# A change to a kernel

A Trainium2 kernel in raw Bass. Each change is traced through the code before it is run; then its result is given, and at the end why.

## The inputs

From the reference program:

~~~python
D_MODEL = 1024
BATCH = 1
SEQ = 1024
DEPTH = 1
ATT_HEADS = 8
ATT_HEAD_DIM = 64
ATT_WIDTH = ATT_HEADS * ATT_HEAD_DIM
Q_BLOCK = 128
FORGET_BIAS_CENTER = 2.0
GM_GROUPS = 4
GM_GROUP_DIM = 128
GM_WIDTH = GM_GROUPS * GM_GROUP_DIM
GM_CHUNK = 128
PEER_HEADS = 8
PEER_KEY_DIM = 256
PEER_HALF = PEER_KEY_DIM // 2
N_KEYS = 128
N_EXPERTS = N_KEYS * N_KEYS
PEER_TOPK = 16
PEER_TOK_BLOCK = 128
IN_COLS = 3 * ATT_WIDTH + ATT_HEADS + 2 * GM_WIDTH + 2 * D_MODEL
SPLIT_POINTS = (ATT_WIDTH, 2 * ATT_WIDTH, 3 * ATT_WIDTH, 3 * ATT_WIDTH + ATT_HEADS,
                3 * ATT_WIDTH + ATT_HEADS + 2 * GM_WIDTH,
                3 * ATT_WIDTH + ATT_HEADS + 2 * GM_WIDTH + D_MODEL)
EPS = 1e-6
kernel_name = "fox_gmlp_peer_adaln_hybrid"
_drawn_inputs = setup_inputs
def setup_inputs(seed: int = 0) -> dict:
    key = jax.random.key(seed)
    ks = jax.random.split(key, 20)
    nrm = jax.random.normal
    L, D = DEPTH, D_MODEL
    return {
        "x": nrm(ks[0], (BATCH, SEQ, D), jnp.float32),
        "c": nrm(ks[1], (BATCH, D), jnp.float32),
        "w_mod": nrm(ks[2], (L, D, 6 * D), jnp.float32) * (0.5 * D ** -0.5),
        "b_mod": nrm(ks[3], (L, 6 * D), jnp.float32) * 0.02,
        "norm1_g": 1.0 + 0.05 * nrm(ks[4], (L, D), jnp.float32),
        "w_in": nrm(ks[5], (L, D, IN_COLS), jnp.float32) * D ** -0.5,
        "b_forget": FORGET_BIAS_CENTER + 0.5 * nrm(ks[6], (L, ATT_HEADS), jnp.float32),
        "ln_v_g": 1.0 + 0.05 * nrm(ks[7], (L, GM_WIDTH), jnp.float32),
        "w_spatial": nrm(ks[8], (L, GM_GROUPS, GM_CHUNK, GM_CHUNK), jnp.float32) * GM_CHUNK ** -0.5,
        "b_spatial": 1.0 + 0.1 * nrm(ks[9], (L, GM_GROUPS, GM_CHUNK), jnp.float32),
        "w_branch_a": nrm(ks[10], (L, ATT_WIDTH, D), jnp.float32) * ATT_WIDTH ** -0.5,
        "w_branch_b": nrm(ks[11], (L, GM_WIDTH, D), jnp.float32) * GM_WIDTH ** -0.5,
        "w_out": nrm(ks[12], (L, D, D), jnp.float32) * D ** -0.5,
        "norm2_g": 1.0 + 0.05 * nrm(ks[13], (L, D), jnp.float32),
        "w_query": nrm(ks[14], (L, D, PEER_HEADS * PEER_KEY_DIM), jnp.float32) * D ** -0.5,
        "sub_keys": nrm(ks[15], (L, PEER_HEADS, 2, N_KEYS, PEER_HALF), jnp.float32) * PEER_HALF ** -0.5,
        "expert_u": nrm(ks[16], (L, N_EXPERTS, D), jnp.float32) * D ** -0.5,
        "expert_v": nrm(ks[17], (L, N_EXPERTS, D), jnp.float32) * PEER_HEADS ** -0.5,
        "final_g": 1.0 + 0.05 * nrm(ks[18], (D,), jnp.float32),
    }
def setup_inputs(seed=0):
    import zlib
    import numpy as np
    out = dict(_drawn_inputs(seed))
    spreads = {}
    factors = {'b_mod': 3.358,
     'norm1_g': 4.522,
     'b_forget': 2.716,
     'ln_v_g': 8.0,
     'b_spatial': 4.318,
     'norm2_g': 14.066}
    for name, (base, spread) in spreads.items():
        noise = np.random.default_rng([zlib.crc32(name.encode()), seed]).standard_normal(out[name].shape)
        drawn = base * np.exp(spread * noise) if base else spread * noise
        out[name] = __import__('jax').numpy.asarray(drawn.astype(out[name].dtype))
    for name, factor in factors.items():
        out[name] = (out[name] * factor).astype(out[name].dtype)
    return out
~~~

## The kernel

This version passes the check below. Parts that the changes do not touch are left out, as marked.

~~~python
from contextlib import ExitStack
import concourse.bass as bass
from concourse import mybir
F32 = mybir.dt.float32
F32R = mybir.dt.float32r
BF16 = mybir.dt.bfloat16
F16 = mybir.dt.float16
U32 = mybir.dt.uint32
ALU = mybir.AluOpType
ACT = mybir.ActivationFunctionType
AX = mybir.AxisListType
P = 128
D = 1024
SEQ = 1024
KD = D // P
TT = SEQ // P
HALF = 512
NH, DH = 8, 64
AW = NH * DH
GG, GD = 4, 128
GW = GG * GD
PH, TOPK, NKEYS = 8, 16, 128
PHALF = 128
NEXP = NKEYS * NKEYS
EPS = 1e-6
CW = 256
# ... lines 27 to 31 left out
DENSE = SEQ - GATHERED * P
HD = DENSE // 2
# ... lines 34 to 41 left out
        self.nc, self.ctx, self.kept = nc, ctx, KEEP
        self.early, self.early_sems = ExitStack(), []
        self.second, self.second_sems = ExitStack(), []
        self.psum = ctx.enter_context(nc.psum_tensor("psum", [P, 8, HALF], F32))
        self.bank = [self.psum[:, n, :] for n in range(8)]
    def sem(self, name, lasting=False):
        stack, sems = {False: (self.early, self.early_sems), RETRIEVE: (self.second, self.second_sems)}.get(lasting, (None, None))
        s = (stack or self.ctx).enter_context(self.nc.semaphore(name))
        if stack:
            sems.append(s)
        return s
# ... lines 53 to 74 left out
    def at(self, name, kb, shape, dt=F32):
        return self.nc.alloc_sbuf_tensor_at(name, shape, dt, offset=BASE + int(kb * KB))
# ... lines 77 to 86 left out
        self.hi = core.at(name + "_hi", kb_hi, shape, F32R)
        self.lo = core.at(name + "_lo", kb_lo, shape, F32R)
class Part:
    def __init__(self, halves, at):
        self.hi, self.lo = halves.hi[:, at], halves.lo[:, at]
# ... lines 92 to 94 left out
    def __init__(self, core, tag, raw, hi, lo, cw=CW, free=4, lasting=False):
# ... lines 96 to 103 left out
    def load(self, sp, s, i, parts, ahead=False):
# ... lines 105 to 124 left out
    def channels_unit(self, nc, pe, bank, s, nb, x, half, unit, kbs=range(KD), xk=0):
# ... lines 126 to 141 left out
    cols = slice(first * KD, end * KD)
# ... lines 143 to 151 left out
        self.squares = core.at(f"{tag}_squares", kb_squares, [P, D])
        self.tmp = [core.at(f"{tag}_tmp{k}", kb_tmp + 2 * k, [P, HALF]) for k in range(4)]
        self.ss, self.root, self.rstd = (core.at(f"{tag}_s{k}", kb_sums + k / 8, [P, TT]) for k in range(3))
# ... lines 155 to 164 left out
        at = slice(half * TT // 2, (half + 1) * TT // 2)
        nc.scalar.activation(self.root[:, at], self.ss[:, at], ACT.Sqrt).then_inc(self.root_done, 1)
    def invert(self, nc, dve, half):
        at = slice(half * TT // 2, (half + 1) * TT // 2)
# ... lines 169 to 185 left out
        self.nc, self.core, self.t, self.ring, self.sk, self.w_query, self.sub_keys, self.h = nc, core, t, ring, sk, w_query, sub_keys, h
        self.sk_t = core.at("rt_sk_t", 144, [P, 2 * PH, NKEYS])
        self.sk_in, self.sk_turned, self.sc_copied = (core.sem(f"rt_{n}", RETRIEVE) for n in ("sk_in", "sk_turned", "sc_copied"))
    def sync(self, sp):
        self.ring.load(sp, 0, 0, [(0, self.w_query[0, :, 0:CW])], ahead=True)
        for n in range(2):
            sp.dma_start(self.sk[:, n * PH:(n + 1) * PH, :], self.sub_keys[0, n * PH // 2:(n + 1) * PH // 2].rearrange(
                "h p k d -> k (h p) d")).then_inc(self.sk_in, 16)
# ... lines 194 to 222 left out
        self.nc, self.core, self.t, self.begin = nc, core, t, begin
# ... lines 224 to 229 left out
        self.first = Halves(core, "mg_first", 112, 116, [P, 4, CW])
# ... lines 231 to 236 left out
        self.g1, self.scaled, self.squares = (core.at(f"ro_{n}", 84 + 4 * k, [P, D]) for k, n in enumerate(("g1", "scaled", "squares")))
        self.tmp = [core.at(f"ro_tmp{k}", 184 + 4 * k, [P, KD, P]) for k in range(2)]
        self.ss, self.root, self.rstd = (core.at(f"ro_s{k}", 192 + k / 8, [P, TT]) for k in range(3))
# ... lines 240 to 242 left out
        self.units = [(0, b, half, side) for side in (1, 0) for b in range(2) for half in (1, 0)] + [
            (c, b, half, side) for c in range(1, self.NC) for b in range(2) for half in range(2) for side in range(2)]
# ... lines 245 to 248 left out
        self.x2_done, self.squared, self.averaged, self.rooted, self.xn_done, self.turned, self.affine, self.halved = (
            core.sem(f"ro_{n}") for n in ("x2_done", "squared", "averaged", "rooted", "xn_done", "turned", "affine", "halved"))
# ... lines 251 to 256 left out
        cols = slice(c * CW, (c + 1) * CW)
# ... lines 258 to 275 left out
        at = self.out_columns(c) * CW
# ... lines 277 to 384 left out
    def weigh(self, dve, n):
        nc = self.nc
        c, b, half, side = self.units[n]
        to, k = slice(half * HALF, (half + 1) * HALF), 2 * half
        own, other = (4, 2 * b + half) if c == 0 else (k, k + 1)
        dve.wait_ge(self.products, n + 1)
        dve.wait_ge(self.gate_open, 2 * c + b + 1)
        if n == 2:
            dve.wait_ge(self.attended, self.ATTENDED)
        nc.vector.tensor_tensor(self.part[other if side else own][:], self.core.bank[self.bank(n)], self.gate[b][:, side, to],
                                ALU.mult).then_inc(self.evicted, 1)
        if side == (c > 0):
            dve.drain()
            nc.vector.tensor_tensor(self.part[own][:], self.part[own][:], self.part[other][:], ALU.add)
            dve.drain()
            split(nc, self.m.hi[:, 2 * c + b, to], self.m.lo[:, 2 * c + b, to], self.part[own][:]).then_inc(self.gate_used, 1)
            if c == 0:
                dve.drain()
# ... lines 403 to 443 left out
        c, b, half, side = self.units[n]
# ... lines 445 to 454 left out
        ops = [(a[:, k0 + k, b * P:(b + 1) * P], v[k]) for a, v in ((w.lo, hi), (w.hi, lo), (w.hi, hi)) for k in range(4)]
        return [(n, m, len(ops), out, lhsT, rhs) for m, (lhsT, rhs) in enumerate(ops)]
    def merge(self, pe, ops):
        for n, m, end, out, lhsT, rhs in ops:
# ... lines 459 to 518 left out
def front(nc, core, t, x, c_in, b_mod, norm1_g, norm2_g, ln_v_g, b_forget, norm, ring, ring_g, w_in, w_mod, w_spatial, b_spatial,
# ... lines 520 to 527 left out
    root, rstd = core.at("gm_root", 194.375, [P, TT]), core.at("gm_rstd", 194.5, [P, TT])
# ... lines 529 to 547 left out
    stored, qk_hi = core.sems("pj_stored", 4, True), core.sem("pj_qk_hi")
# ... lines 549 to 553 left out
    multiplied, summed, gates_ready, gates_turned, rows_ready = (
        core.sem(f"gm_{n}") for n in ("multiplied", "summed", "gates_ready", "gates_turned", "rows_ready"))
    groups = [("u", COL_U, 2, 4), ("gv", COL_GV, 2, TT), ("f", COL_F, 1, 2), ("v", COL_V, 2, TT), ("qk", 0, 4, 4)]
    slots = [(kind, col + CW * c, c, per) for kind, col, n, per in groups for c in range(n)]
    first = [sum(slot[3] for slot in slots[:n]) for n in range(len(slots) + 1)]
    at_slot = {kind: [n for n, slot in enumerate(slots) if slot[0] == kind][-1] for kind, _, _, _ in groups}
    GV, F, V, LAST = at_slot["gv"], at_slot["f"], at_slot["v"], len(slots) - 1
# ... lines 561 to 575 left out
    mx, neg, total, inv = (core.keep(f"at_s{n}", [P, 4]) for n in range(4))
    q_in, k_in, decay_in = core.sems("at_q_in", 2), core.sems("at_k_in", 2), core.sems("at_decay_in", 2)
    scored, logits, shifted, exped, scaled, turned_p, weight_raised, weight_lowered, weighed, folded = (
        core.sem(f"at_{n}") for n in ("scored", "logits", "shifted", "exped", "scaled", "turned", "weight_raised",
                                      "weight_lowered", "weighed", "folded"))
# ... lines 581 to 583 left out
    AHEAD_GATES = 2
# ... lines 585 to 596 left out
        half = 1 - n // 4
        return n % 4, slice(half * HALF, (half + 1) * HALF)
    units = [(g, half) for g in range(GG) for half in range(2)]
    def free_at(n):
        return first[n - 1] + ring.FREE if n else 0
    with nc.Block() as block:
# ... lines 603 to 1196 left out
        def _(act):
# ... lines 1198 to 1215 left out
            def affine(n):
# ... lines 1217 to 1219 left out
                if n >= 4:
                    act.wait_ge(norm.halved, n - 3)
                    nc.scalar.activation(h.hi[:, k, half * HALF:(half + 1) * HALF], src, ACT.Identity, bias=t.b1[:, k:k + 1],
                                         scale=t.a1[:, k:k + 1])
                nc.scalar.activation(norm.tmp[n % 4][:], src, ACT.Identity, bias=t.b1[:, k:k + 1],
                                     scale=t.a1[:, k:k + 1]).then_inc(norm.affine, 1)
# ... lines 1226 to 1251 left out
            for n, (kind, col, c, per) in enumerate(slots):
# ... lines 1253 to 1257 left out
                for j in range(per):
# ... lines 1259 to 1268 left out
                    elif kind == "f":
                        ins = nc.scalar.activation(z[0:NH, j * HALF:(j + 1) * HALF], bank[0:NH, :], ACT.Identity,
                                                   bias=t.b_forget[0:NH, 0:1])
# ... lines 1272 to 1295 left out
            def exp(u):
# ... lines 1297 to 1299 left out
                nc.scalar.activation(prob[u % 4][:, 0:n], prob[u % 4][:, 0:n], ACT.Exp, bias=neg[:, u % 4:u % 4 + 1],
                                     scale=DH ** -0.5, accum_out=total[:, u % 4:u % 4 + 1]).then_inc(exped, 1)
# ... lines 1302 to 1395 left out
class Ahead:
# ... lines 1397 to 1402 left out
        self.nc, self.core, self.t, self.h = nc, core, t, h
# ... lines 1404 to 1406 left out
        self.un_in, self.stored = core.sems("ah_un_in", 2, True), core.sems("ah_stored", 2, True)
# ... lines 1408 to 1411 left out
        at = self.core.at
# ... lines 1413 to 1419 left out
        at = self.core.at
# ... lines 1421 to 1428 left out
    def load_columns(self, sp, n, m):
        sp.wait_ge(self.hidden, n * 2 + 2)
        step, e = divmod(self.block(n), 2)
# ... lines 1432 to 1439 left out
    def load(self, sp, n, m):
# ... lines 1441 to 1463 left out
    def hide(self, pe, n, m, half):
# ... lines 1465 to 1469 left out
        to = slice(half * HD, (half + 1) * HD)
        ops = [(a[:, k, :], b[:, k, to]) for a, b in ((self.ut_lo[m], self.h.hi), (self.ut_hi[m], self.h.lo), (self.ut_hi[m], self.h.hi))
# ... lines 1472 to 1475 left out
    def upper(self, act, n, m):
        for q in range(2):
            act.wait_ge(self.turned, (n - self.HEADS) * 2 + (q + 5))
            act.wait_ge(self.hidden, n * 2 + 2)
            self.nc.scalar.activation(self.ut(self.ut_hi, m, q), self.turn_bank[q].rearrange("p (k n) -> p k n", k=4),
                                      ACT.Copy).then_inc(self.hi_out, 1)
    def lower(self, act, n, m):
        for q in range(2):
            act.wait_ge(self.left, (n - self.HEADS) * 2 + (q + 1))
            self.nc.scalar.activation(self.ut(self.ut_lo, m, q), self.turn_bank[q].rearrange("p (k n) -> p k n", k=4),
                                      ACT.Copy).then_inc(self.lo_out, 1)
    def gelu(self, act, n, half, first=False):
# ... lines 1488 to 1497 left out
def retrieve(nc, core, t, ring, begin, w_query, h, pick_i, pick_j, gate, ahead, h_rows):
# ... lines 1499 to 1526 left out
    with nc.Block() as block:
# ... lines 1528 to 1598 left out
        def _(pe):
            ahead.prime_tensor(pe)
            def units(d, half, j):
                ring.channels_unit(nc, pe, core.bank[j % 2], d % 2, j % 2, h, half, d * U + j)
            def scores(h, half):
                pe.wait_ge(q_copied, h * U + 2 * half + 2)
                for m in range(2 * half, 2 * half + 2):
                    pe.wait_ge(sc_copied, 4 + h * U + m - 1)
                    for k in range(4):
                        tt, p = 2 * m + k // 2, k % 2
# ... lines 1609 to 1646 left out
        def _(act):
            ahead.prime_scalar(act)
            def exponentials(h):
# ... lines 1650 to 1652 left out
                for tt in range(TT):
                    ins = nc.scalar.activation(gate[:, tt, h * TOPK:(h + 1) * TOPK], best[:, tt, :], ACT.Exp,
                                               bias=lowest[:, tt:tt + 1], accum_out=esum[:, tt, h:h + 1])
# ... lines 1656 to 1721 left out
        def _(dve):
# ... lines 1723 to 1803 left out
            def conclude_last(h):
# ... lines 1805 to 1812 left out
                for p, pick in enumerate((pick_i, pick_j)):
                    first, second = (last_hot[:, p, :, a, :].rearrange("p (t k) b -> p t k b", t=TT) for a in range(2))
# ... lines 1815 to 1822 left out
            LAST = PH - 1
# ... lines 1824 to 1834 left out
class Scatter:
    G = 16
    def __init__(self, nc, core, t, ahead):
        self.nc, self.core, self.t, self.ahead = nc, core, t, ahead
# ... lines 1839 to 1852 left out
        self.stored, self.first_stored = core.sems("sc_stored", 2), core.sem("sc_first_stored")
        self.FIRST_STEPS = 4
    GATE_SCALE = 2.0 ** 15
    def prepare(self, pick_i, pick_j, gate, g_row, g_gate):
        nc, core, t = self.nc, self.core, self.t
# ... lines 1858 to 1896 left out
    def vector(self, dve, then):
        nc = self.nc
        keys = self.iota[:].unsqueeze(1).to_broadcast([P, self.G // 2, NKEYS, 2])
        for g in range(self.GROUPS):
            s = g % 2
            if g >= 2:
                dve.wait_ge(self.placed, g - 1)
            nc.vector.tensor_tensor(self.hot_j[s][:], keys, self.pairs(self.jt, g), ALU.is_equal)
            nc.vector.tensor_tensor(self.hot_i[s][:], keys, self.pairs(self.it, g), ALU.is_equal)
            dve.drain()
            nc.vector.tensor_tensor(self.hot_g[0][s][:], self.hot_j[s][:], self.pairs(self.gp[0], g), ALU.mult)
            nc.vector.tensor_tensor(self.hot_g[1][s][:], self.hot_j[s][:], self.pairs(self.gp[1], g), ALU.mult).then_inc(self.hot_dve, 1)
            then(g)
    def tensor(self, pe, then):
# ... lines 1911 to 1914 left out
        for g in range(self.GROUPS):
            pe.wait_ge(self.hot_dve, g + 1)
            for q in range(self.G // 4):
                if g >= 1:
                    pe.wait_ge(self.evicted, 4 * (g - 1) + q + 1)
                for tt in range(4):
                    pair, one = (q * 4 + tt) // 2, tt % 2
# ... lines 1922 to 1937 left out
    def scalar(self, act, then):
# ... lines 1939 to 1941 left out
        for g in range(self.GROUPS):
# ... lines 1943 to 1946 left out
            for q in range(self.G // 4):
                act.wait_ge(self.copied, 4 * g + q + 1)
                b0 = (g % self.NG) * self.G + q * 4
                self.nc.scalar.activation(self.w[s][:, :, b0:b0 + 4], self.core.bank[4 + q].rearrange("p (t j) -> p j t", t=4), ACT.Copy,
                                          scale=1.0 / self.GATE_SCALE).then_inc(self.evicted, 1)
# ... lines 1952 to 1961 left out
    def store(self, eng, tile, first=0, end=NKEYS // 2, done=None):
        eng.dma_start(self.t.w_dram[first:end, :, tile:tile + 1, :].rearrange("c j b n -> j c (b n)"),
                      self.w[tile % 2][:, 2 * first:2 * end, :].rearrange("p (c e) t -> p c (e t)", e=2)).then_inc(
                          done or self.stored[tile % 2], 16)
    def stored_first(self, eng):
        eng.wait_ge(self.stored[0], (self.TILES + 1) // 2 * 16)
        eng.wait_ge(self.stored[1], (self.TILES // 2 - 1) * 16)
        eng.wait_ge(self.first_stored, 16)
    def sync(self, sp, then):
        ahead = self.ahead
        for k in range(1, 3):
            ahead.load(sp, *self.job(k))
        for g in range(self.GROUPS):
            tile, k = g // self.NG, g // 3
            if k < self.JOBS and g % 3 < 2:
                ahead.store(sp, self.job(k)[0], g % 3)
            if k + 3 < self.JOBS and g % 3 == 1:
                ahead.load(sp, *self.job(k + 3))
            if g % self.NG == self.NG - 1 and tile < self.TILES - 1:
                sp.wait_ge(self.evicted, 4 * (g + 1))
                self.store(sp, tile)
            then(g)
    def stored_all(self, eng):
        for s in range(2):
            eng.wait_ge(self.stored[s], self.TILES // 2 * 16)
def experts(nc, core, t, expert_u, expert_u_t, expert_v, h, h_rows, acc, g_row, g_gate, ahead, scatter, end):
    PRIME = 24
    NSTEP = NKEYS // 2
    NB = DENSE // t.WB
    NKEPT = 4
    KEPT = NKEPT // 2
    NU = DENSE // P - KEPT
    PERIOD = 4
# ... lines 1995 to 1998 left out
    vn = core.at("ex_vn", 164, [P, 4, HALF])
    vh = Halves(core, "ex_v", 172, 180, [P, 4, HALF])
    w = [core.at(f"ex_w{s}", 84 + 5 * s, [P, NB, 2 * t.WB]) for s in range(2)]
# ... lines 2002 to 2008 stand in the diff
    FIRST_PARTS = ((1, 2), (3, 4), (5, 6, 7), (8, 9), (10, 11), (12, 13), (14, 15, 16), (17, 18), (19, 20), (21, 22), (23, 24, 25), (26, 27))
    PEELED = len(FIRST_PARTS) // PERIOD
    u_row = [core.at(f"ex_u_row{k}", 140 + 4 * k, [P, D]) for k in range(3)]
    v_row = [core.at(f"ex_v_row{k}", 152 + 4 * k, [P, D]) for k in range(3)]
# ... lines 2013 to 2016 left out
    un_in, vn_in, w_in = core.sem("ex_un_in"), core.sem("ex_vn_in"), core.sems("ex_w_in", 2)
    u_row_in, v_row_in = core.sems("ex_u_row_in", 3), core.sems("ex_v_row_in", 3)
    u_hi, u_lo, v_hi, v_lo, hidden, gelued, weighed, c_hi, c_lo, summed, added = (
        core.sem(f"ex_{n}") for n in ("u_hi", "u_lo", "v_hi", "v_lo", "hidden", "gelued", "weighed", "c_hi", "c_lo",
                                      "summed", "added"))
    row_used, dot_gelued, pre_in, cleared, indexed, carried = (
        core.sem(f"ex_{n}") for n in ("row_used", "dot_gelued", "pre_in", "cleared", "indexed", "carried"))
    zeroed = core.sem("ex_zeroed")
# ... lines 2025 to 2028 left out
    def units(j):
        return 2 if j % PERIOD == PERIOD - 1 or late[0] and j == PERIOD + 1 else 4
# ... lines 2031 to 2034 left out
    def blocks(j):
        return units(j) // 2
    def blocks_before(i, j, n):
        if late[0]:
            return i * (PER // 2 - 1) + (LATE + LATE_BEFORE[j] // 2 + n)
        return i * (PER // 2) + (j // PERIOD * (PER // 2) + 2 * (j % PERIOD) + n)
    def periods(eng, first, last):
        for start, end, is_late in ((first, LATE, False), (LATE, last, True)):
# ... lines 2043 to 2045 left out
    def c_set(j):
        return 1 if j % 2 else j % PERIOD
    def x(j, n, first=False):
        if first:
            return first_out[j][n]
        return act_out[n % 2] if n < 2 or j % 2 == 0 else pre[n % 2]
    def whole(j, e):
        return e == 0 or j % 2 == 0
    def v_flat(v):
        return v[:].rearrange("p (k a) n -> p k (a n)", a=2)
    ORDER = (("share", 0), ("kept", 0), ("share", 1), ("kept", 1), ("share", 2))
# ... lines 2057 to 2062 left out
    def load_u(sp, i, j, first=False):
        c, n = i * PERIOD + j, blocks(j)
        if not first:
            sp.wait_ge(u_lo, blocks_before(i, j, PRIME))
        sp.dma_start(un[:, 0:n].rearrange("p e k x -> p (e k x)"),
                     expert_u_t[bass.ds(c, 1), :, 0:n, :].rearrange("c p e f -> p (c e f)")).then_inc(un_in, 16)
    def load_v(sp, i, j):
        sp.wait_ge(v_hi, i * PERIOD + (j + PRIME))
        sp.wait_ge(v_lo, i * PERIOD + (j + PRIME))
        sp.dma_start(vn[:], v_rows[:, bass.ds(i * (2 * PERIOD) + j // 2 * 4, 4), j % 2 * HALF:(j % 2 + 1) * HALF]).then_inc(vn_in, 16)
    def load_w(sp, c, s):
        sp.wait_ge(weighed, c * 4 + (PRIME - 4))
        sp.dma_start(w[s][:].rearrange("p b n -> p (b n)"),
                     t.w_dram[bass.ds(c, 1)].rearrange("c j b n -> j (c b n)")).then_inc(w_in[s], 16)
    def load_pre(sp, i, second=False):
        sp.wait_ge(c_lo, i * (4 * PERIOD) + ((16 if second else 8) + PRIME))
        n = i + (ahead.EVERY - LATE) if second else i
        for half in range(2):
            sp.dma_start(pre[half][:], ahead.dram[bass.ds(n, 1), :, half, :].rearrange("a e t -> e (a t)")).then_inc(pre_in, 16)
    NI = NSTEP // PERIOD - 1
# ... lines 2083 to 2085 left out
    def share_banks(j, hiding=4):
        return [(n - j) % 4 for n in ((0, 1, 2) if hiding == 4 else (2, 0, 1))]
    with nc.Block() as block:
        @block.sync
        def _(sp):
# ... lines 2091 to 2104 left out
            for half in range(2):
                sp.wait_ge(ahead.stored[half], ahead.BLOCKS * 16)
            scatter.stored_all(sp)
            def step(i, j):
                load_u(sp, i, j + 3)
                load_w(sp, i * PERIOD + (j + 3), (j + 1) % 2)
                load_v(sp, i, j + 1)
                if j == 0 or late[0] and j == 2:
                    load_pre(sp, i, j == 2)
            for i in periods(sp, 0, NI):
                for j in range(PERIOD):
                    step(i, j)
            step(NI, 0)
# ... lines 2118 to 2124 stand in the diff
            def gather(all_rows, to, s, col, done):
                nc.gpsimd.indirect_dma_start(to[:], None, all_rows, bass.IndirectOffsetOnAxis(row[s][:, col:col + 1], 0)).then_inc(done, 16)
            def refill(c, s, slot, all_rows, to, col, done):
# ... lines 2128 to 2145 left out
            pool.wait_ge(scatter.stored[1], scatter.TILES // 2 * 16)
            pool.wait_ge(scatter.first_stored, 16)
            nc.gpsimd.memset(acc[:, KEPT:TT, :].rearrange("p t d -> p (t d)"), 0.0).then_inc(zeroed, 1)
            with pool.Fori(0, NSTEP // 2 - 1) as i:
                for s in range(2):
                    rows(i * 2 + s, s)
            rows(NSTEP - 2, 0)
            rows(NSTEP - 1, 1, last=True)
        @block.tensor
        def _(pe):
            late[0] = False
            pe.sem_inc(hidden, PRIME)
            pe.sem_inc(summed, PRIME)
            def hide(n, bank):
                e, half = n // 2, n % 2
                ops = [(ut(a, e, k), b[:, k, half * HD:(half + 1) * HD])
                       for a, b in ((h.lo, h.hi), (h.hi, h.lo), (h.hi, h.hi)) for k in range(KD)]
# ... lines 2163 to 2170 stand in the diff
                if not kept:
                    last.then_inc(summed, 1)
            def u_split(i, j, e):
                pe.wait_ge(u_hi, blocks_before(i, j, e + 1 + PRIME))
                pe.wait_ge(u_lo, blocks_before(i, j, e + 1 + PRIME))
            def freed(i, unit):
                kind, j, n = unit
                if kind == "hide":
                    pe.wait_ge(gelued, before(i, j, n + 1 + PRIME))
                else:
# ... lines 2181 to 2187 stand in the diff
                    held[bank] = unit
                    return core.bank[bank]
                if hiding:
                    for n, bank in enumerate(hide_banks(j)):
                        if n % 2 == 0:
                            u_split(i, j + 2, n // 2)
                        take(bank, ("hide", j + 2, n))
                        hide(n, bank)
                pe.wait_ge(c_lo, i * (4 * PERIOD) + (4 * (j // 2 * 2 + 2) + PRIME))
                pe.wait_ge(v_hi, i * PERIOD + (j + 1 + PRIME))
                pe.wait_ge(v_lo, i * PERIOD + (j + 1 + PRIME))
# ... lines 2199 to 2207 stand in the diff
                        pe.wait_ge(ahead.lo_out, 2 * (ahead.BLOCKS - ahead.HEADS) + 2)
                        pe.wait_ge(ahead.gelued, 2 * ahead.BLOCKS + 2)
# ... lines 2210 to 2220 left out
            LATEST = {0: ("hide", 2, -1), 1: ("share", -1, 1), 2: ("share", -1, 2), 3: ("share", -1, 2)}
            for i in periods(pe, 0, NI):
                held = dict(LATEST)
                for j in range(PERIOD):
# ... lines 2225 to 2232 stand in the diff
            act.sem_inc(u_hi, PRIME)
            act.sem_inc(v_hi, PRIME)
            act.sem_inc(gelued, PRIME)
            act.sem_inc(c_hi, PRIME)
            def split_u(i, j, e):
# ... lines 2238 to 2245 left out
                nc.scalar.activation(ut_block(h.hi, e), un[:, e], ACT.Copy).then_inc(u_hi, 1)
            def split_v(c):
# ... lines 2248 to 2271 stand in the diff
                        act.wait_ge(hidden, before(i, j, n + 1 + PRIME))
                        if n < 2:
# ... lines 2274 to 2276 left out
                        nc.scalar.activation(x(j, n)[:], core.bank[banks[n]][:, 0:HD], ACT.Gelu_apprx_tanh).then_inc(gelued, 1)
                    if j % 2 == 0 and n % 2:
                        upper_block(i, j, n // 2)
            def gelu_dots(c, part):
                act.wait_ge(row_used, c * SLOTS + (SLOTS // 2 * part + SLOTS // 2 - 1))
                to = slice(3 * part, 3 * part + 3)
                nc.scalar.activation(act_dot[:, to], dot[:, to], ACT.Gelu_apprx_tanh)
                act.drain()
                for k in range(3 * part, 3 * part + 3):
                    last = nc.scalar.activation(coef[:, k:k + 1], gates[:, bass.ds(c * ROWS + k, 1)], ACT.Copy, scale=act_dot[:, k:k + 1])
                last.then_inc(dot_gelued, 1)
            def indices(c, s, n=2 * ROWS):
                nc.scalar.activation(row[s][:, 0:n], g_rows[:, bass.ds(c * ROWS, n)], ACT.Copy).then_inc(indexed, 1)
# ... lines 2290 to 2293 left out
            def step(i, j, splitting=False, hides=None, parts=None):
# ... lines 2295 to 2301 left out
                if j % 2:
                    act.wait_ge(summed, i * (PERIOD * NU) + ((j + 1) * NU + PRIME))
# ... lines 2304 to 2324 left out
            for half in range(2):
                act.wait_ge(ahead.stored[half], ahead.BLOCKS * 16)
            for n in range(4):
                first_gelu(1, n)
                upper(0, 0, n, True)
                if n % 2:
                    split_u(0, 2, n // 2)
            gelu_dots(0, 0)
            for n in range(4):
                upper(0, 1, n, True)
            act.wait_ge(c_lo, 8 + PRIME)
            split_v(0)
            gelu(0, 2, hide_banks(0))
            for c in range(PEELED * PERIOD):
                j = c % PERIOD
                step(c // PERIOD, j, True, hide_banks(j + 1),
                     [(p // 2, p % 2, (p // 2 + 1) % 2) for p in FIRST_PARTS[c]])
            for i in periods(act, PEELED, NI):
# ... lines 2343 to 2350 stand in the diff
            late[0] = False
            dve.sem_inc(u_lo, PRIME)
            dve.sem_inc(v_lo, PRIME)
            dve.sem_inc(c_lo, PRIME)
            dve.sem_inc(added, PRIME)
            dve.sem_inc(weighed, PRIME)
            def split_u(i, j, e):
                dve.wait_ge(u_hi, blocks_before(i, j, e + 1 + PRIME))
                nc.vector.tensor_tensor(ut_block(h.lo, e), un[:, e], ut_block(h.hi, e).bitcast(F32), ALU.subtract).then_inc(u_lo, 1)
            def split_v(c):
                dve.wait_ge(v_hi, c + (1 + PRIME))
                nc.vector.tensor_tensor(vh.lo[:], vn[:], vh.hi[:].bitcast(F32), ALU.subtract).then_inc(v_lo, 1)
            def row_dot(c, k):
                dve.wait_ge(u_row_in[k % 3], rows_in(c, k))
                nc.vector.tensor_tensor_reduce(out=u_row[k % 3][:], in0=u_row[k % 3][:], in1=h_rows[:, k % 3, :], scale=1.0,
                                               scalar=0.0, op0=ALU.mult, op1=ALU.add, accum_out=dot[:, k:k + 1]).then_inc(row_used, 1)
            def row_add(c, k):
                if k % 3 == 0:
                    dve.wait_ge(dot_gelued, c * 2 + (k // 3 + 1))
                to = acc[:, DENSE // P + k % 3, :]
# ... lines 2371 to 2388 stand in the diff
                if e == 0:
                    dve.wait_ge(w_in[s], i * (PERIOD // 2 * 16) + (j // 2 * 16 + 16))
                dve.wait_ge(gelued, before(i, j, 2 * e + 2 + PRIME))
                g = act_block[:].rearrange("p (b t) -> p b t", t=t.WB)
                nc.vector.tensor_tensor(g, g, w[s][:, :, e * t.WB:(e + 1) * t.WB], ALU.mult).then_inc(weighed, 2)
            def weigh(i, j, n, first=False):
                e, half, s = n // 2, n % 2, j % 2
                if n == 0:
                    dve.wait_ge(w_in[s], i * (PERIOD // 2 * 16) + (j // 2 * 16 + 16))
                if n < units(j):
                    dve.wait_ge(gelued, before(i, j, n + 1 + PRIME))
                elif n == 2:
                    dve.wait_ge(pre_in, i * 64 + (j // PERIOD * 32 + 32 - 32 * LATE) if late[0] else i * 32 + 32)
                g = x(j, n, first)[:].rearrange("p (b t) -> p b t", t=t.WB)
                nc.vector.tensor_tensor(g, g, w[s][:, half * NB // 2:(half + 1) * NB // 2, e * t.WB:(e + 1) * t.WB],
                                        ALU.mult).then_inc(weighed, 1)
            def pair(c, k):
                if k < 3:
                    row_dot(c, 3 + k)
                else:
                    row_dot(c + 1, k - 3)
                row_add(c, k)
            def shares(i, j, banks, splitting=0, part=None):
                c = i * PERIOD + j
                def add(n):
                    to = acc[:, KEPT + n, j % 2 * HALF:(j % 2 + 1) * HALF]
                    dve.wait_ge(summed, c * NU + (n + 1 + PRIME))
                    nc.vector.tensor_tensor(to, core.bank[banks[n]], to, ALU.add).then_inc(added, 1)
                for n in range(NU):
                    if n < splitting:
                        split_u(i, j + 3, n)
                    if part:
                        pair(part[0], part[1] + n)
                    if j >= 0:
                        add(n)
                dve.drain()
# ... lines 2425 to 2444 left out
            nc.vector.memset(core.psum[:, 4:8, :].rearrange("p b n -> p (b n)"), 0.0).then_inc(cleared, 1)
# ... lines 2446 to 2466 left out
            def step(i, j, parts=None):
                c = i * PERIOD + j
                parts = parts or [(c + 2, 0), (c + 2, 3)]
                shares(i, j, share_banks(j, units(j + 2)), blocks(j + 3), parts[0])
                if j % 2:
                    for e in range(2):
                        lower_block(i, j + 2, e)
                split_v(c + 1)
                hides(i, j, parts[1])
                for r, k in parts[2:]:
                    for n in range(3):
                        pair(r, k + n)
            for c in range(PEELED * PERIOD):
                j = c % PERIOD
                step(c // PERIOD, j, [(p // 2, 3 * (p % 2)) for p in FIRST_PARTS[c]])
# ... lines 2482 to 2522 stand in the diff
        sp.dma_start(self.fg[:], self.final_g.rearrange("(a d) -> a d", a=1).to_broadcast([P, D])).then_inc(self.g_in[1], 16)
        for k, c in enumerate(self.ORDER):
# ... lines 2525 to 2545 stand in the diff
                dve.wait_ge(self.g_in[1], 16)
# ... lines 2547 to 2571 stand in the diff
        core = Core(nc, ctx)
        t = core
        t.ident, t.ident_bf = core.keep("ident", [P, P]), core.keep("ident_bf", [P, P], BF16)
# ... lines 2575 to 2577 left out
        t.cols, t.b_forget = core.keep("cols", [P, 80]), core.keep("b_forget_col", [P, 1])
# ... lines 2579 to 2581 left out
        t.b_mod, t.norm1_g, t.norm2_g = t.cols[:, KD:7 * KD], t.cols[:, 7 * KD:8 * KD], t.cols[:, 8 * KD:9 * KD]
        t.gate_rows = core.dram("gate_rows", [2, D])
        t.qk_dram, t.gate_dram = core.dram("qk_dram", [2, 2 * AW, SEQ]), core.dram("gate_dram", [2 * D, SEQ])
# ... lines 2585 to 2620 left out
        acc = core.at("acc", 0, [P, TT, D])
        end = Finish(nc, core, t, final_g, acc, out)
# ... lines 2623 to 2642 left out
~~~

## The check

Each version is built for the chip and then run in the instruction-level simulator with its race detector on. The run must end, and the outputs must be finite and agree with the reference within bounds. A version can fail by a data race, a semaphore race, a deadlock, NaN or inf, wrong values, a read of memory that it has not written, or a refusal by the build. The simulator fills memory that was never written with NaN and refuses most reads of bytes that still belong to an earlier tile. The race detector takes semaphore waits and drains, with what follows from them, as order. Queue order serves between TensorE's matmuls and transposes, except in the row-tile case below; on another engine it does not order a compute instruction's write after an earlier compute instruction's read, whatever the distance. It also counts as data races, when nothing orders them, two engines on one PSUM bank and 32-partition quadrant, reads included; two matmuls from different row tiles of one tiling mode into one bank and quadrant; and two Pool instructions in which different Q7 cores both read or both write the same 16 partitions, the cores being counted from each operand's start partition. A wait on an engine's compute instruction covers its earlier compute instructions. Most reads of SBUF or PSUM bytes last written under another tensor's name are refused, padding included.

## Change 1, to the kernel above

~~~diff
--- before.py
+++ after.py
@@ -2002,7 +2002,9 @@
     act_block = core.at("ex_g", 196, [P, DENSE])
     act_out = [act_block[:, s * HD:(s + 1) * HD] for s in range(2)]
     c_hi_at, c_lo_at = ([[core.at(f"ex_c_{n}{s}{e}", kb, [P, DENSE], F32R) for e, kb in enumerate(kbs)] for s, kbs in enumerate(sets)]
-                        for n, sets in (("hi", ((64, 66.5), (74, 76.5), (0, 2.5))), ("lo", ((69, 71.5), (79, 81.5), (5, -3.875)))))
+                        for n, sets in (("hi", ((64, 66.5), (74, 76.5), (0, 2.5), (188, 190.5))),
+                                     ("lo", ((69, 71.5), (79, 81.5), (5, -3.875), (193, 84)))))
+    LAST = 3
     pre = [core.at(f"ex_pre{k}", kb, [P, HD]) for k, kb in enumerate((-1.375, 94))]
     first_out = [[core.at(f"ex_first{j}{n}", kb + 1.25 * n, [P, HD]) for n in range(4)] for j, kb in enumerate((180, 172))]
     FIRST_TURN = scatter.GROUPS - scatter.NG
@@ -2118,7 +2120,7 @@
             load_v(sp, NI, 2)
             load_v(sp, NI, 3)
             sp.wait_ge(hidden, ALL_HIDDEN)
-            end.sync(sp)
+            end.sync(sp, lambda: sp.wait_ge(v_hi, NSTEP + PRIME))
         @block.gpsimd
         def _(pool):
             u_all, v_all = expert_u[0], expert_v[0]
@@ -2163,8 +2165,8 @@
                 for m, (lhsT, rhs) in enumerate(ops):
                     last = nc.tensor.matmul(core.bank[bank][:, 0:HD], lhsT, rhs, start=m == 0, stop=m == len(ops) - 1)
                 last.then_inc(hidden, 1)
-            def share(s, tt, out, kept, v):
-                ops = [(a[s if e < 2 else 1][e % 2][:, tt * P:(tt + 1) * P], b(e))
+            def share(s, odd, tt, out, kept, v):
+                ops = [(a[s if e < 2 else odd][e % 2][:, tt * P:(tt + 1) * P], b(e))
                        for a, b in ((c_lo_at, v[0]), (c_hi_at, v[1]), (c_hi_at, v[0])) for e in range(4)]
                 for m, (lhsT, rhs) in enumerate(ops):
                     last = nc.tensor.matmul(out, lhsT, rhs, start=m == 0 and not kept, stop=m == len(ops) - 1, skip_group_check=kept)
@@ -2181,7 +2183,7 @@
                     pe.wait_ge(added, i * (PERIOD * NU) + (j * NU + n + 1 + PRIME))
             in_turn = [lambda e: vh.hi[:, e, :], lambda e: vh.lo[:, e, :]]
             at_end = [lambda e: h.hi[:, e // 2, e % 2 * HALF:(e % 2 + 1) * HALF], lambda e: h.lo[:, e // 2, e % 2 * HALF:(e % 2 + 1) * HALF]]
-            def step(i, j, held, hiding=True, v=in_turn):
+            def step(i, j, held, hiding=True, v=in_turn, odd=1):
                 s, dh = c_set(j // 2 * 2), j % 2
                 def take(bank, unit):
                     freed(i, held[bank])
@@ -2199,9 +2201,9 @@
                 banks = share_banks(j, units(j + 2) if hiding else 4)
                 for kind, n in ORDER:
                     if kind == "share":
-                        share(s, KEPT + n, take(banks[n], ("share", j, n)), False, v)
+                        share(s, odd, KEPT + n, take(banks[n], ("share", j, n)), False, v)
                     else:
-                        share(s, n, core.bank[4 + 2 * n + dh], True, v)
+                        share(s, odd, n, core.bank[4 + 2 * n + dh], True, v)
             def among(g):
                 if g > FIRST_TURN:
                     if g == FIRST_TURN + 1:
@@ -2225,8 +2227,10 @@
                     step(i, j, held)
                 assert {bank: unit[0] for bank, unit in held.items()} == {0: "hide", 1: "share", 2: "share", 3: "share"} or late[0]
             held = dict(LATEST)
-            for j in range(PERIOD):
-                step(NI, j, held, j < PERIOD - 2, at_end if j == PERIOD - 1 else in_turn)
+            for j in range(2):
+                step(NI, j, held)
+            step(NI, 2, held, False, at_end, LAST)
+            step(NI, 3, held, False, in_turn, LAST)
         @block.scalar
         def _(act):
             late[0] = False
@@ -2248,24 +2252,24 @@
                 act.wait_ge(vn_in, c * 16 + 16)
                 act.wait_ge(summed, c * NU + PRIME)
                 nc.scalar.activation(vh.hi[:], vn[:], ACT.Copy).then_inc(v_hi, 1)
-            def split_last_v():
-                act.wait_ge(vn_in, NSTEP * 16)
+            def split_v_at_end():
+                act.wait_ge(vn_in, (NSTEP - 1) * 16)
                 act.wait_ge(hidden, ALL_HIDDEN)
                 nc.scalar.activation(h.hi[:, 0:2, :], v_flat(vn), ACT.Copy).then_inc(v_hi, 1)
             def first_gelu(j, n):
                 act.wait_ge(hidden, 4 * j + n + 1 + PRIME)
                 nc.scalar.activation(x(j, n, True)[:], core.bank[n][:, 0:HD], ACT.Gelu_apprx_tanh).then_inc(gelued, 1)
-            def upper(i, j, n, first=False):
+            def upper(i, j, n, first=False, last=False):
                 e, half = n // 2, n % 2
                 act.wait_ge(weighed, i * (4 * PERIOD) + (4 * j + n + 1 + PRIME))
-                nc.scalar.activation(c_hi_at[c_set(j)][e][:, half * HD:(half + 1) * HD], x(j, n, first)[:], ACT.Copy).then_inc(c_hi, 1)
-            def upper_block(i, j, e):
+                nc.scalar.activation(c_hi_at[LAST if last else c_set(j)][e][:, half * HD:(half + 1) * HD], x(j, n, first)[:], ACT.Copy).then_inc(c_hi, 1)
+            def upper_block(i, j, e, last=False):
                 if not whole(j, e):
                     for n in (2, 3):
-                        upper(i, j, n)
+                        upper(i, j, n, last=last)
                     return
                 act.wait_ge(weighed, i * (4 * PERIOD) + (4 * j + 2 * e + 2 + PRIME))
-                nc.scalar.activation(c_hi_at[c_set(j)][e][:], act_block[:], ACT.Copy).then_inc(c_hi, 2)
+                nc.scalar.activation(c_hi_at[LAST if last else c_set(j)][e][:], act_block[:], ACT.Copy).then_inc(c_hi, 2)
             def gelu(i, j, banks):
                 for n in range(4):
                     if n < units(j):
@@ -2343,8 +2347,13 @@
                 for j in range(PERIOD):
                     step(i, j, True, hide_banks(j + 1))
             step(NI, 0, True, hide_banks(1), [(NSTEP - 2, 0, 0), (NSTEP - 2, 1, 1, ROWS)])
-            step(NI, 1, False, None, [(NSTEP - 1, 0, 0), (NSTEP - 1, 1, 0, 0)])
-            split_last_v()
+            act.wait_ge(u_lo, blocks_before(NI, 3, 1 + PRIME))
+            for e in range(2):
+                upper_block(NI, 3, e, True)
+            split_v_at_end()
+            gelu_dots(NSTEP - 1, 0)
+            split_v(NSTEP - 1)
+            gelu_dots(NSTEP - 1, 1)
             end.scalar(act)
         @block.vector
         def _(dve):
@@ -2371,18 +2380,20 @@
                 dve.wait_ge(v_row_in[k % 3], rows_in(c, k))
                 nc.vector.scalar_tensor_tensor(out=to, in0=v_row[k % 3][:], scalar=coef[:, k:k + 1], in1=to,
                                                op0=ALU.mult, op1=ALU.add).then_inc(row_used, 1)
-            def lower(i, j, n, first=False):
+            def lower(i, j, n, first=False, last=False):
                 e, to = n // 2, slice(n % 2 * HD, (n % 2 + 1) * HD)
                 dve.wait_ge(c_hi, i * (4 * PERIOD) + (4 * j + n + 1 + PRIME))
-                nc.vector.tensor_tensor(c_lo_at[c_set(j)][e][:, to], x(j, n, first)[:], c_hi_at[c_set(j)][e][:, to].bitcast(F32),
+                s = LAST if last else c_set(j)
+                nc.vector.tensor_tensor(c_lo_at[s][e][:, to], x(j, n, first)[:], c_hi_at[s][e][:, to].bitcast(F32),
                                         ALU.subtract).then_inc(c_lo, 1)
-            def lower_block(i, j, e):
+            def lower_block(i, j, e, last=False):
                 if not whole(j, e):
                     for n in (2, 3):
-                        lower(i, j, n)
+                        lower(i, j, n, last=last)
                     return
+                s = LAST if last else c_set(j)
                 dve.wait_ge(c_hi, i * (4 * PERIOD) + (4 * j + 2 * e + 2 + PRIME))
-                nc.vector.tensor_tensor(c_lo_at[c_set(j)][e][:], act_block[:], c_hi_at[c_set(j)][e][:].bitcast(F32),
+                nc.vector.tensor_tensor(c_lo_at[s][e][:], act_block[:], c_hi_at[s][e][:].bitcast(F32),
                                         ALU.subtract).then_inc(c_lo, 2)
             def weigh_block(i, j, e):
                 s = j % 2
@@ -2482,41 +2493,58 @@
             for i in periods(dve, PEELED, NI):
                 for j in range(PERIOD):
                     step(i, j)
-            step(NI, 0)
-            c = NI * PERIOD + 1
-            shares(NI, 1, share_banks(1, units(3)), 0, (c + 2, 0))
+            c = NSTEP - 2
+            shares(NI, 0, share_banks(0, units(2)), blocks(3), (c, 0))
+            split_v(c - 1)
+            weigh_block(NI, 3, 0)
+            for n in (2, 3):
+                weigh(NI, 3, n)
+            pair(c, 3)
             for e in range(2):
-                lower_block(NI, 3, e)
+                lower_block(NI, 3, e, True)
+            pair(c, 4)
+            dve.wait_ge(v_hi, NSTEP - 1 + PRIME)
+            nc.vector.tensor_tensor(h.lo[:, 0:2, :], v_flat(vn), h.hi[:, 0:2, :].bitcast(F32), ALU.subtract).then_inc(v_lo, 1)
+            pair(c, 5)
+            def add(j, n):
+                to = acc[:, KEPT + n, j % 2 * HALF:(j % 2 + 1) * HALF]
+                dve.wait_ge(summed, (NI * PERIOD + j) * NU + (n + 1 + PRIME))
+                banks = share_banks(1, units(3)) if j == 1 else share_banks(j)
+                nc.vector.tensor_tensor(to, core.bank[banks[n]], to, ALU.add).then_inc(added, 1)
+            def share_ended(j, n):
+                dve.wait_ge(summed, (NI * PERIOD + j) * NU + (n + 1 + PRIME))
+            pair(c + 1, 0)
+            add(1, 0)
+            add(1, 1)
+            pair(c + 1, 1)
+            add(1, 2)
             split_v(c + 1)
-            for k in range(3):
-                row_add(NSTEP - 1, 3 + k)
-            dve.wait_ge(v_hi, NSTEP + PRIME)
-            nc.vector.tensor_tensor(h.lo[:, 0:2, :], v_flat(vn), h.hi[:, 0:2, :].bitcast(F32), ALU.subtract).then_inc(v_lo, 1)
-            shares(NI, 2, share_banks(2))
-            def add_last(n):
-                to = acc[:, KEPT + n, HALF:D]
-                dve.wait_ge(summed, (NSTEP - 1) * NU + (n + 1 + PRIME))
-                nc.vector.tensor_tensor(to, core.bank[share_banks(PERIOD - 1)[n]], to, ALU.add).then_inc(added, 1)
-            end.vector(dve, add_last)
+            pair(c + 1, 2)
+            end.vector(dve, lambda k: row_add(NSTEP - 1, 3 + k), add, share_ended)
 class Finish:
-    ORDER = (5, 6, 7, 2, 3, 4, 0, 1)
-    LOADS = (0, 2, 3, 5, 6, 8)
-    ADDS = {2: (0,), 3: (1,), 4: (2,)}
+    ORDER = (5, 6, 7, 2, 3, 0, 4, 1)
+    LOADS = (0, 2, 3, 5, 6, 7, 8)
+    LATER = 2
     def __init__(self, nc, core, t, final_g, acc, out):
         self.nc, self.core, self.t, self.final_g, self.acc, self.out = nc, core, t, final_g, acc, out
         self.xs = [core.at(f"fi_xs{n}", kb, [P, size, D]) for n, (kb, size) in enumerate(((40, 6), (104, 2)))]
         self.g2, self.fg = core.at("fi_g2", 112, [P, D]), core.at("fi_fg", 116, [P, D])
         self.squares = core.at("fi_squares", 120, [P, D])
         self.ss, self.root, self.inv = (core.at(f"fi_s{k}", 124 + k / 8, [P, TT]) for k in range(3))
+        self.kept = [core.at(f"fi_kept{c}", 140 + 4 * c, [P, D]) for c in range(2)]
+        self.eps = core.at("fi_eps", 124.5, [P, 1])
         self.x_in, self.g_in = core.sems("fi_x_in", len(self.LOADS) - 1), core.sems("fi_g_in", 2)
-        self.summed, self.squared, self.averaged, self.rooted, self.normed, self.stored = (
-            core.sem(f"fi_{n}") for n in ("summed", "squared", "averaged", "rooted", "normed", "stored"))
+        self.summed, self.rooted, self.normed, self.stored = (core.sem(f"fi_{n}") for n in ("summed", "rooted", "normed", "stored"))
     def x(self, k, n=1):
         tiles, k = (self.xs[0], k) if k < 6 else (self.xs[1], k - 6)
         return tiles[:, k, :] if n == 1 else tiles[:, k:k + n, :]
-    def sync(self, sp):
+    def weighed(self, c):
+        return self.kept[c] if c < 2 else self.acc[:, c, :]
+    def sync(self, sp, values_loaded):
         sp.dma_start(self.g2[:], self.t.gate_rows[1:2, :].to_broadcast([P, D])).then_inc(self.g_in[0], 16)
         for load, (k, end) in enumerate(zip(self.LOADS, self.LOADS[1:])):
+            if load == self.LATER:
+                values_loaded()
             c, n = self.ORDER[k], end - k
             src = self.t.x2_dram[c * P:(c + n) * P, :]
             sp.dma_start(self.x(k, n), src if n == 1 else src.rearrange("(t p) d -> p t d", p=P)).then_inc(self.x_in[load], 16)
@@ -2525,21 +2553,17 @@
             sp.wait_ge(self.normed, k + 1)
             sp.dma_start(self.out[0, c * P:(c + 1) * P, :], self.x(k)).then_inc(self.stored, 16)
         sp.wait_ge(self.stored, TT * 16)
-    def vector(self, dve, add_last):
+    def vector(self, dve, row_add, add, share_ended):
         nc, acc = self.nc, self.acc
-        def total(k):
-            c = self.ORDER[k]
-            moe = self.core.psum[:, 4 + 2 * c:6 + 2 * c, :].rearrange("p b n -> p (b n)") if c < 2 else acc[:, c, :]
-            nc.vector.tensor_tensor(acc[:, c, :], moe, self.g2[:], ALU.mult)
-            for n in self.ADDS.get(k, ()):
-                add_last(n)
-            dve.drain()
+        def weigh(c, cols):
+            moe = acc[:, c, cols] if c >= 2 else self.core.bank[4 + 2 * c + cols.start // HALF]
+            nc.vector.tensor_tensor(self.weighed(c)[:, cols], moe, self.g2[:, cols], ALU.mult)
+        def total(c, cols):
+            k = self.ORDER.index(c)
             dve.wait_ge(self.x_in[max(n for n, at in enumerate(self.LOADS) if at <= k)], 16)
-            nc.vector.tensor_tensor(self.x(k), self.x(k), acc[:, c, :], ALU.add).then_inc(self.summed, 1)
-        def average(k):
-            dve.wait_ge(self.squared, k + 1)
-            nc.vector.tensor_scalar(self.ss[:, k:k + 1], self.ss[:, k:k + 1], 1.0 / D, EPS, ALU.mult, ALU.add).then_inc(self.averaged, 1)
-        def norm(k):
+            return nc.vector.tensor_tensor(self.x(k)[:, cols], self.x(k)[:, cols], self.weighed(c)[:, cols], ALU.add)
+        def norm(c):
+            k = self.ORDER.index(c)
             dve.wait_ge(self.rooted, k + 1)
             nc.vector.reciprocal(self.inv[:, k:k + 1], self.root[:, k:k + 1])
             if k == 0:
@@ -2547,25 +2571,65 @@
             dve.drain()
             nc.vector.scalar_tensor_tensor(out=self.x(k), in0=self.x(k), scalar=self.inv[:, k:k + 1], in1=self.fg[:],
                                            op0=ALU.mult, op1=ALU.mult).then_inc(self.normed, 1)
+        whole, half = slice(0, D), (slice(0, HALF), slice(HALF, D))
+        nc.vector.memset(self.eps[:], EPS)
         dve.wait_ge(self.g_in[0], 16)
-        for k in range(TT + 3):
-            if k < TT:
-                total(k)
-            if 2 <= k < TT + 2:
-                average(k - 2)
-            if k >= 3:
-                norm(k - 3)
+        row_add(0)
+        add(2, 0)
+        row_add(1)
+        dve.drain()
+        weigh(5, whole)
+        weigh(6, whole)
+        add(2, 1)
+        row_add(2)
+        dve.drain()
+        total(5, whole).then_inc(self.summed, 1)
+        weigh(7, whole)
+        total(6, whole).then_inc(self.summed, 1)
+        add(2, 2)
+        dve.drain()
+        total(7, whole).then_inc(self.summed, 1)
+        for c in (2, 3, 0):
+            weigh(c, half[0])
+        norm(5)
+        for c in (2, 3, 0):
+            total(c, half[0])
+        norm(6)
+        for c in (4, 1):
+            weigh(c, half[0])
+        add(3, 0)
+        dve.drain()
+        weigh(2, half[1])
+        for c in (4, 1):
+            total(c, half[0])
+        dve.drain()
+        total(2, half[1]).then_inc(self.summed, 1)
+        norm(7)
+        add(3, 1)
+        weigh(0, half[1])
+        dve.drain()
+        weigh(3, half[1])
+        share_ended(3, 2)
+        weigh(1, half[1])
+        dve.drain()
+        total(3, half[1]).then_inc(self.summed, 1)
+        total(0, half[1]).then_inc(self.summed, 1)
+        add(3, 2)
+        norm(2)
+        weigh(4, half[1])
+        norm(3)
+        total(4, half[1]).then_inc(self.summed, 1)
+        norm(0)
+        total(1, half[1]).then_inc(self.summed, 1)
+        norm(4)
+        norm(1)
     def scalar(self, act):
-        for k in range(TT + 1):
-            if k < TT:
-                act.wait_ge(self.summed, k + 1)
-                if k:
-                    act.drain()
-                self.nc.scalar.activation(self.squares[:], self.x(k), ACT.Square, accum_out=self.ss[:, k:k + 1])
-                act.drain().then_inc(self.squared, 1)
-            if k:
-                act.wait_ge(self.averaged, k)
-                self.nc.scalar.activation(self.root[:, k - 1:k], self.ss[:, k - 1:k], ACT.Sqrt).then_inc(self.rooted, 1)
+        for k in range(TT):
+            act.wait_ge(self.summed, k + 1)
+            self.nc.scalar.activation(self.squares[:], self.x(k), ACT.Square, accum_out=self.ss[:, k:k + 1])
+            act.drain()
+            self.nc.scalar.activation(self.root[:, k:k + 1], self.ss[:, k:k + 1], ACT.Sqrt, bias=self.eps[:],
+                                      scale=1.0 / D).then_inc(self.rooted, 1)
 def decoder_layer(nc, x, c, w_mod, b_mod, norm1_g, w_in, b_forget, ln_v_g, w_spatial, b_spatial, w_branch_a, w_branch_b,
           w_out, norm2_g, w_query, sub_keys, expert_u, expert_v, final_g, expert_u_t, out):
     with ExitStack() as ctx:
~~~

### Trace

1. The hunks in order.
   - `c_hi_at`/`c_lo_at` gain set 3: hi 188 and 190.5, lo 193 and 84 (2.5 KiB each). `LAST = 3`.
   - SP gives `end.sync` a wait on `v_hi`.
   - PE: `share` and `step` take `odd`. The last period runs steps 0 and 1 with hiding, step 2 with `at_end`, step 3 with `in_turn`.
   - ACT: uppers of (NI,3) go to set 3, then `split_v_at_end`, `gelu_dots(63,0)`, `split_v(63)`, `gelu_dots(63,1)`.
   - DVE: lowers go to set 3. The tail is unrolled, with `add` and `share_ended`.
   - `Finish`: new `ORDER` and `LOADS`, `kept` at 140 and 144, `eps` at 124.5, `squared` and `averaged` gone, totals by column halves, and Sqrt with bias and scale.

2. Set indices. `c_set(0)=0`, `c_set(1)=c_set(3)=1`, `c_set(2)=2`. PE steps 0 and 1 use s=0, odd=1. Steps 2 and 3 use s=`c_set(2)`=2, odd=3. ACT and DVE write (NI,3) with `last=True`, so set 3. PE waits `c_lo` ≥ NI*16+16+PRIME, and (NI,3) contributes 2+1+1. The removed ACT wait on `summed` protected set 1 from steps 0 and 1. Set 3 has no such reader.

3. What lies under set 3? 84 to 86.5 is `w[0]` (84 to 89). Its last reader is the weighing of (NI,2) on DVE, followed by the `dve.drain()` that ends `shares(NI, 0, ...)`. `load_w` in SP's `step(NI, 0)` fills `w[1]`, and (NI,3) reads `w[1]`. The declaration of `un` is left out; its 8 KiB would fit 188 to 196. In that case ACT's `act.wait_ge(u_lo, blocks_before(NI, 3, 1 + PRIME))` covers DVE's last read, and DVE's own wait on `u_hi` covers ACT's reads. DVE's write at 193 follows the drain in `shares`. 195.5 stays below `act_block` at 196. Closed, with that address inferred.

4. Weighing of (NI,3). `weigh_block` waits `w_in[1]` and `gelued`, which needs PE's hides in step(NI,1). Those need `u_lo` of (NI,3), incremented in `shares(NI,0,...,blocks(3)=1,...)`, and banks 3 and 0, freed by a gelu of (NI,2) and by step 0's first add. `weigh(NI,3,2)` keeps the `pre_in` wait. `lower` reads `x` after `c_hi`, whose producer waited on `weighed`, so the in-place value is ordered.

5. Values for 62 and 63. `v_hi` goes 62 (`split_v(61)`), 63 (`split_v_at_end`), 64 (`split_v(63)`). PE step 2 waits 63 and reads `h`; step 3 waits 64 and reads `vh`. `split_v_at_end` waits `vn_in` 63*16 and `ALL_HIDDEN`, so neither `h` nor the split U in it is still read by PE. DVE writes `h.lo[:,0:2]` after `v_hi` 63. `load_v(NI,3)` waits for both counts to reach 63 before overwriting `vn`. The flattening puts `vn[:,e]` at k=e//2, column half e%2, as `at_end` reads.

6. Is there a cycle? ACT's `split_v(63)` waits `summed` 63*NU, all of step 2. Step 2's banks are 2, 3, 0. Bank 2 is freed by step 0's third add, 3 and 0 by add(1,1) and add(1,2) (step 1's banks are 1, 3, 0). Those adds precede DVE's `split_v(c + 1)`. Before them, `pair(63,0)` waits `dot_gelued` 127, and ACT's `gelu_dots(63,0)` precedes `split_v(63)`. `row_add(0)` in `end.vector` waits 128, from `gelu_dots(63,1)`, whose `row_used` threshold is met after pair(63,2). No add(2,n) is needed by then. SP's `values_loaded` wait comes after load_v, `g2` and loads 0 and 1, and the chain to `v_hi` 64 uses none of the later loads. No cycle.

7. DVE has no drain from pair(62,3) to `end.vector`. Is acc tile 5 raced by row_add(62,3), (63,0) and (63,3)? Each waits on `dot_gelued`. The producer waited `row_used` at c*12+5 or c*12+11. The initial count is left out; a pair adds 2, and the passing schedule needs row_add(63,3) to wait on a count met by then, so an offset of at least 5. With 5 or 6, 63*12+5 is reached only after row_add(62,4), which orders tiles 5 and 6. The same holds at +11, for tiles 5 and 6. add(1,n) touches columns last written before the drain of `shares(NI,0)`, and add(2,n) columns written in it. Closed, given that offset.

8. `end.vector`, same-engine reads:
   - row_add(0), row_add(1), drain, weigh 5 and 6; row_add(2), drain, total 5, weigh 7, total 6; add(2,2), drain, total 7.
   - Weigh half 0 of 2, 3, 0; `norm(5)` drains; their totals follow. `norm(6)` drains after the totals. Weigh half 0 of 4 and 1, add(3,0), drain, weigh(2,half 1), totals of 4 and 1, drain, total(2,half 1).
   - add(3,1), weigh(0,half 1), drain, weigh(3,half 1), weigh(1,half 1), drain, totals 3 and 0.
   - add(3,2), `norm(2)` drains, weigh(4,half 1), `norm(3)` drains, total 4; `norm(0)`, total 1. Every RAW has a drain between, for writes made in `end.vector`.

9. PSUM. `weigh(0, half[0])` and `weigh(1, half[0])` read banks 4 and 6 after add(2,2) waited for step 2's last share, which follows both kept matmuls in `ORDER`. Step 3 writes banks 5 and 7. Bank 5 is read after `summed` of share (3,1), which follows kept 0; bank 7 after `share_ended(3,2)`, which follows kept 1. The Trainium skill's PSUM page asks for guarding by bank and quadrant, and this meets it. add(3,n) uses banks 1, 2, 3, with refill gated by `added`.

10. `kept` lies on `u_row[0]` and `u_row[1]`. The last row_dots waited for the last gathers, and drains precede the first write. It is needed because set 2 occupies acc 0 to 7.5 while PE reads it. `weighed(c)` reads only the new names for c<2. Both column halves are written before their total.

11. Order of counts. Completing totals: 5,6,7,2,3,0,4,1, which is `ORDER`; the norms are the same. Loads are (5,6), 7, (2,3), 0, 4, 1, six semaphores for seven bounds. The first half's total is covered by the increment on the second. No norm comes before its own total.

12. ACT tail. `eps` is set before the first `summed` increment. The drain after Square orders `ss` before Sqrt and `squares` before the next Square. sqrt(ss/D+EPS) equals the earlier two-step form. A [P,1] bias on ACTIVATE is legal by the Trainium skill's ScalarE page. `eps` at 124.5 clears the three sums ending by 124.3, and the `h` reads there ended with `ALL_HIDDEN`.

13. Weighing. No fault is met. The riskiest new accesses are set 3 over the U staging, closed by ACT's `u_lo` wait, and bank 7 in `weigh(1, half[1])`, closed by `share_ended(3, 2)`. What remains rests on left-out addresses and the `row_used` start. The forecast is a pass.

Verdict before the run: it passes the check (chance of passing: 82 in 100).

### Result

The version passed the check.

## Why change 1 passed

A near version failed with a data race:

~~~text
RaceCondition: Single-core race (core 0)
WRITE(acc_12374) without proper synchronization with prior op READ(ex_c_hi20_12395) which is PE instruction #16448, but this WRITE is only synchronized with PE instructions through #16427.
Prior Instruction I-17504 :  PE Matmult out=[dt.float32@psum_set+2560:[[4096, 128], [1, 512]]] in=[dt.float32r@ex_v_hi_12386_set:[[2048, 128], [1, 512]], dt.float32r@ex_c_hi20_12395_set:[[640, 128], [1, 128]]] start_tensor_calc=False stop_tensor_calc=False tile_size=(128, 128) tile_position=(0, 0) 
[cut]
~~~

From that version to this one:

~~~diff
--- before.py
+++ after.py
@@ -2532,4 +2532,5 @@
         self.squares = core.at("fi_squares", 120, [P, D])
         self.ss, self.root, self.inv = (core.at(f"fi_s{k}", 124 + k / 8, [P, TT]) for k in range(3))
+        self.kept = [core.at(f"fi_kept{c}", 140 + 4 * c, [P, D]) for c in range(2)]
         self.eps = core.at("fi_eps", 124.5, [P, 1])
         self.x_in, self.g_in = core.sems("fi_x_in", len(self.LOADS) - 1), core.sems("fi_g_in", 2)
@@ -2538,4 +2539,6 @@
         tiles, k = (self.xs[0], k) if k < 6 else (self.xs[1], k - 6)
         return tiles[:, k, :] if n == 1 else tiles[:, k:k + n, :]
+    def weighed(self, c):
+        return self.kept[c] if c < 2 else self.acc[:, c, :]
     def sync(self, sp, values_loaded):
         sp.dma_start(self.g2[:], self.t.gate_rows[1:2, :].to_broadcast([P, D])).then_inc(self.g_in[0], 16)
@@ -2555,9 +2558,9 @@
         def weigh(c, cols):
             moe = acc[:, c, cols] if c >= 2 else self.core.bank[4 + 2 * c + cols.start // HALF]
-            nc.vector.tensor_tensor(acc[:, c, cols], moe, self.g2[:, cols], ALU.mult)
+            nc.vector.tensor_tensor(self.weighed(c)[:, cols], moe, self.g2[:, cols], ALU.mult)
         def total(c, cols):
             k = self.ORDER.index(c)
             dve.wait_ge(self.x_in[max(n for n, at in enumerate(self.LOADS) if at <= k)], 16)
-            return nc.vector.tensor_tensor(self.x(k)[:, cols], self.x(k)[:, cols], acc[:, c, cols], ALU.add)
+            return nc.vector.tensor_tensor(self.x(k)[:, cols], self.x(k)[:, cols], self.weighed(c)[:, cols], ALU.add)
         def norm(c):
             k = self.ORDER.index(c)
~~~

The easiest place to break is the output of `weigh` for tiles 0 and 1. Set 2 of the coefficients lies at 0, 2.5, 5 and -3.875, the first three on `acc` tiles 0 and 1. PE reads set 2 in steps 2 and 3 of the last period, before this change as after it, since `step` takes `c_set(j // 2 * 2)`. What the change moves is the weighing of tiles 0 and 1: it used to follow all of `add_last`, and their first halves now come before `add(3, 0)`. `weigh(0, half[0])` is issued after `add(2, 2)`, which waits only for step 2's shares, so step 3's matmuls may still be reading.

The near version wrote `acc[:, c, cols]` there. Its message names a WRITE to `acc` against a READ of `ex_c_hi20`, by a matmul whose other operand is `ex_v_hi`. That is the `in_turn` source, which in the last period's set 2 steps only step 3 uses. The write was synchronized with PE only through #16427, while the reader is #16448. The DVE instruction is not named; likely it is the first-half weighing of tile 0.

Here `weighed(c)` returns `self.kept[c]` for c < 2, at 140 and 144. These lie on `u_row[0]` and `u_row[1]`, whose last `row_dot` comes before the drains in `end.vector`. `total` reads the same `kept` tiles. The deciding rule, from the message and the stated check, is that a write needs a wait covering the other engine's earlier read.

The trace in hindsight. The forecast was right. Step 10 decided it: `kept` "is needed because set 2 occupies acc 0 to 7.5 while PE reads it", which is the near version's fault.

Step 8's "Every RAW has a drain between" holds when recounted for writes made in `end.vector`: for instance `norm(5)` drains between weighing half 0 of 2, 3, 0 and their totals, and `norm(0)` drains before total(1, half 1).

Steps 3 and 7 rested on left-out lines, the address of `un` and the initial count of `row_used`. The pass settles both doubts for the simulator only; the chip was not run.

To carry over. When a change moves a write of an accumulator earlier, and an aliased operand set lies under that accumulator, check the write against the last matmul that reads the set, not only against the results it consumes.
